# A change to a kernel

A Trainium2 kernel in Tile. Each change is traced through the code before it is run; then its result is given, and at the end why.

## The inputs

From the reference program:

~~~python
D_MODEL = 2048
BATCH = 1
SEQ = 256
DEPTH = 2
CHUNK = 64
N_MEM = 256
N_BRANCH = 4
BRANCH_WIDTH = D_MODEL // 4
HEAD_DIM = 128
N_HEADS = BRANCH_WIDTH // HEAD_DIM
IDX_HEADS = 8
IDX_DIM = 64
TOPK_MAX = 256
Q_BLOCK = 128
ROPE_BASE = 10000.0
EPS = 1e-6
W = BRANCH_WIDTH
SPLIT_SIZES = (W, W, W, W, IDX_HEADS * IDX_DIM, IDX_DIM, IDX_HEADS,
               W, W, W, W,
               W, W, W, W,
               W, W,
               N_BRANCH * D_MODEL)
IN_WIDTH = sum(SPLIT_SIZES)
kernel_name = 'hybrid_dsa_retnet_hgrn2_gated_block'
_drawn_inputs = setup_inputs
def setup_inputs(seed: int = 0) -> dict:
    key = jax.random.key(seed)
    ks = jax.random.split(key, 12)
    x = jax.random.normal(ks[0], (BATCH, SEQ, D_MODEL), jnp.float32)
    mem = jax.random.normal(ks[1], (BATCH, N_MEM, D_MODEL), jnp.float32)
    norm_g = 1.0 + 0.02 * jax.random.normal(ks[2], (DEPTH, D_MODEL), jnp.float32)
    w_in = jax.random.normal(ks[3], (DEPTH, D_MODEL, IN_WIDTH), jnp.float32) * D_MODEL ** -0.5
    qk_norm_g = 1.0 + 0.02 * jax.random.normal(ks[4], (DEPTH, 4, HEAD_DIM), jnp.float32)
    ret_norm_g = 1.0 + 0.02 * jax.random.normal(ks[5], (DEPTH, N_HEADS, HEAD_DIM), jnp.float32)
    hgrn_norm_g = 1.0 + 0.02 * jax.random.normal(ks[6], (DEPTH, N_HEADS, HEAD_DIM), jnp.float32)
    lb_logits = 0.5 * jax.random.normal(ks[7], (DEPTH, N_HEADS, HEAD_DIM), jnp.float32)
    w_mem_kv = jax.random.normal(ks[8], (DEPTH, D_MODEL, 2 * W), jnp.float32) * D_MODEL ** -0.5
    w_branch = jax.random.normal(ks[9], (DEPTH, N_BRANCH, W, D_MODEL), jnp.float32) * W ** -0.5
    w_out = jax.random.normal(ks[10], (DEPTH, D_MODEL, D_MODEL), jnp.float32) * D_MODEL ** -0.5
    return {'x': x, 'mem': mem, 'norm_g': norm_g, 'w_in': w_in, 'qk_norm_g': qk_norm_g,
            'ret_norm_g': ret_norm_g, 'hgrn_norm_g': hgrn_norm_g, 'lb_logits': lb_logits,
            'w_mem_kv': w_mem_kv, 'w_branch': w_branch, 'w_out': w_out}
def setup_inputs(seed=0):
    import zlib
    import numpy as np
    out = dict(_drawn_inputs(seed))
    spreads = {}
    factors = {'qk_norm_g': 8.0, 'ret_norm_g': 5.241, 'hgrn_norm_g': 5.611}
    for name, (base, spread) in spreads.items():
        noise = np.random.default_rng([zlib.crc32(name.encode()), seed]).standard_normal(out[name].shape)
        drawn = base * np.exp(spread * noise) if base else spread * noise
        out[name] = jnp.asarray(drawn.astype(out[name].dtype))
    for name, factor in factors.items():
        out[name] = (out[name] * factor).astype(out[name].dtype)
    return out
~~~

## The kernel

This version passes the check below.

~~~python
from collections import deque
from contextlib import ExitStack
import numpy as np
import concourse.bass as bass
import concourse.tile as tile
from concourse import mybir
from concourse._compat import with_exitstack
F32 = mybir.dt.float32
F32R = mybir.dt.float32r
U8 = mybir.dt.uint8
AF = mybir.ActivationFunctionType
OP = mybir.AluOpType
AX = mybir.AxisListType
DM, S, L, W, NH, HD, CH = 2048, 256, 2, 512, 4, 128, 64
NIH, NID, TOPK = 8, 64, 64
EPS = 1e-6
ISQ = HD ** -0.5
NEG, TAKEN, BETWEEN = -3.0e38, -3.3e38, -3.1e38
O_AQ, O_AK, O_AV, O_AZ, O_QI, O_KI = 0, 512, 1024, 1536, 2048, 2560
O_BQ, O_BK, O_BV, O_BZ = 2632, 3144, 3656, 4168
O_CF, O_CI, O_CQ, O_CZ = 4680, 5192, 5704, 6216
O_MQ, O_MZ, O_G = 6728, 7240, 7752
INW = O_G + 4 * DM
BR_ORDER = (2, 0, 3, 1)
CHUNKS = (
    [(O_CF, 512), (O_CQ, 512), (O_CI, 512), (O_CZ, 512)]
    + [(O_QI, 256), (O_QI + 256, 328), (O_AQ, 512), (O_AK, 512), (O_AV, 512), (O_AZ, 512)]
    + [(O_MQ, 512), (O_MZ, 512), (O_BQ, 512), (O_BK, 512), (O_BV, 512), (O_BZ, 512)]
    + [(O_G + n * DM + d * 512, 512) for d in range(4) for n in BR_ORDER]
)
CHUNK_AT, _o = {}, 0
for _c, _n in CHUNKS:
    CHUNK_AT[_c] = _o
    _o += DM * _n
assert _o == DM * INW
C_ID, C_D, C_COS, C_SIN, C_LEV = 0, 32, 32 + 1536, 32 + 1536 + 256, 32 + 1536 + 512
QUADS, FROM = (2, 8), (0, 1, 2, 0, 1, 0)
C_END = C_LEV + 16 + 48 * len(QUADS)
def shape_constants():
    c = np.zeros((128, C_END), np.float32)
    s = np.arange(128) % 32
    c[:, C_ID:C_ID + 32] = s[:, None] == np.arange(32)[None, :]
    log_g = np.log1p(-np.exp2(-5.0 - np.arange(NH)))
    t = np.arange(S)
    dist = np.abs(t[None, :] - t[:, None])
    seen = (t[:, None] // CH) <= (t[None, :] // CH)
    dec = np.where(seen[:, None, :], np.exp(log_g[None, :, None] * dist[:, None, :]), 0.0) * ISQ
    c[:, C_D:C_D + 1024] = dec[:128].reshape(128, 1024)
    c[:, C_D + 1024:C_D + 1536] = dec[128:, :, 128:].reshape(128, 512)
    inv = np.float32(10000.0) ** (-np.arange(0, HD, 2, dtype=np.float32) / np.float32(HD))
    ang = t.astype(np.float32)[:, None] * inv[None, :]
    cos, sin = np.cos(ang), np.sin(ang)
    for i in range(2):
        r = slice(128 * i, 128 * i + 128)
        c[:, C_COS + 128 * i:C_COS + 128 * i + 128] = np.concatenate([cos[r], cos[r]], 1)
        c[:, C_SIN + 128 * i:C_SIN + 128 * i + 128] = np.concatenate([-sin[r], sin[r]], 1)
    c[:, C_LEV:C_LEV + 16] = s[:, None] == 2 * np.arange(16)[None, :]
    for i, m in enumerate(QUADS):
        at, block = np.divmod(np.arange(48), 6 * m)
        start = 4 * m * at + m * np.array(FROM)[block // m]
        c[:, C_LEV + 16 + 48 * i:C_LEV + 64 + 48 * i] = (s[:, None] >= start) & (s[:, None] < start + m)
    return c
class Task:
    def __init__(self, steps):
        self.steps, self.done, self.value = steps, False, None
    def step(self):
        try:
            return next(self.steps) is not BLOCKED
        except StopIteration as e:
            self.done, self.value = True, e.value
            return True
BLOCKED = object()
MEM_ORDER = (
    ((0, 0), (1, 0), (0, 1), (1, 1), (0, 2), (0, 3), (1, 2), (1, 3)),
    ((0, 0), (0, 1), (0, 2), (0, 3), (1, 0), (1, 1), (1, 2), (1, 3)),
)
PAIR_ORDER = ((0, 0), (0, 1), (0, 2), (1, 0), (1, 1), (1, 2), (0, 3), (1, 3))
GEN, HL, RAW = 18, 4, 4
MOVES, STEPS, BANKS, WARM = 4, 2, 2, 9
class Stream:
    def __init__(self):
        self.loaded = self.cut = self.used = self.ticks = self.idle = self.banks = 0
        self.owed = self.due = self.sent = 0
        self.raw, self.parts, self.tasks, self.moves = deque(), deque(), [], deque()
    def add(self, steps):
        t = Task(steps)
        self.tasks.append(t)
        return t
    def rest(self, n):
        until = self.ticks + n
        while self.ticks < until:
            yield BLOCKED
    def bank(self):
        while self.banks == BANKS:
            yield BLOCKED
        self.banks += 1
    def free(self):
        self.banks -= 1
    def tick(self, part=1.0):
        self.ticks += part
        self.owed = min(self.owed + MOVES * part, MOVES)
        while self.owed >= 1 and self.moves:
            self.owed -= 1
            self.sent += 1
            self.moves.popleft()(self.sent)
    def pump(self, part):
        self.tick(part)
        self.due = min(self.due + STEPS * part, STEPS)
        for t in list(self.tasks):
            if self.due < 1:
                break
            self.due -= t.step()
            if t.done:
                self.tasks.remove(t)
    def finish(self, t):
        while not t.done:
            moved = t.step()
            if t.done:
                self.tasks.remove(t)
            elif not moved:
                ahead = self.tasks[:self.tasks.index(t)]
                if not any(u.step() for u in ahead):
                    self.tick()
                    self.idle += 1
                    assert self.idle < 1000
                self.tasks = [u for u in self.tasks if not u.done]
        return t.value
def gemm_plan(wmem, win, wbr, wout):
    p = []
    def add(src, off, n, nb=4):
        p.extend((src, off + b * 512 * n, n) for b in range(nb))
    for l in range(L):
        p.extend((wmem, (2 * l + i) * DM * 512 + b * 512 * 512, 512) for i, b in MEM_ORDER[l])
    def pair(*at):
        p.extend((src, off + b * 512 * 512, 512) for (src, off), b in ((at[i], b) for i, b in PAIR_ORDER))
    for l in range(L):
        pair(*((win, l * DM * INW + CHUNK_AT[c]) for c in (O_CF, O_CQ)))
        for c, n in CHUNKS[2:16]:
            add(win, l * DM * INW + CHUNK_AT[c], n)
        for d in range(4):
            for n in BR_ORDER:
                add(win, l * DM * INW + CHUNK_AT[O_G + n * DM + d * 512], 512)
                add(wbr, ((l * 4 + n) * 4 + d) * W * 512, 512, 1)
        pair(*((wout, (l * 4 + c) * DM * 512) for c in range(2)))
        for c in range(2, 4):
            add(wout, (l * 4 + c) * DM * 512, 512)
    return p
def wait_for(box, key):
    while key not in box:
        yield BLOCKED
    return box[key]
@with_exitstack
def trunk(ctx: ExitStack, tc: tile.TileContext, x, xt, memt, ng, qkg, hg, lbl, win, wmem, wbr, wout,
          cf, out):
    nc = tc.nc
    te, ve, ac, po, sy = nc.tensor, nc.vector, nc.scalar, nc.gpsimd, nc.sync
    cst = ctx.enter_context(tc.tile_pool(name="cst", bufs=1))
    wpool = ctx.enter_context(tc.tile_pool(name="wpool", bufs=HL))
    gen = ctx.enter_context(tc.tile_pool(name="gen", bufs=GEN))
    xtp = ctx.enter_context(tc.tile_pool(name="xtp", bufs=8))
    sml = ctx.enter_context(tc.tile_pool(name="sml", bufs=24))
    psg = ctx.enter_context(tc.tile_pool(name="psg", bufs=2, space=bass.MemoryType.PSUM))
    psb = ctx.enter_context(tc.tile_pool(name="psb", bufs=2, space=bass.MemoryType.PSUM))
    def G(shape, name, dt=F32):
        return gen.tile(shape, dt, tag="g", name=name)
    def SM(n, name):
        return sml.tile([128, n], F32, tag="s", name=name)
    def PB(name):
        return psb.tile([128, 1024], F32, tag="pb", name=name)
    def dram(t, off, pitch, n):
        return bass.AP(tensor=t.tensor, offset=t.offset + off, ap=[[pitch, 128], [1, n]])
    xs = cst.tile([128, 2, DM], F32, name="xs")
    csb = cst.tile([128, C_END], F32, name="csb")
    msb = cst.tile([128, C_END - C_LEV], U8, name="msb")
    ones = cst.tile([128, 32], F32, name="ones")
    ngs = cst.tile([128, L, 16], F32, name="ngs")
    qks = cst.tile([128, L, 4], F32, name="qks")
    hgs = cst.tile([128, 2, W], F32, name="hgs")
    lbs = cst.tile([128, L, NH], F32, name="lbs")
    nhalf = cst.tile([128, 1], F32, name="nhalf")
    ident = csb[:, C_ID:C_ID + 32]
    ve.memset(nhalf, -0.5)
    ve.memset(ones, 1.0)
    plan = gemm_plan(wmem, win, wbr, wout)
    stream = Stream()
    def load(fine=False):
        src, off, n = plan[stream.loaded]
        raw = wpool.tile([128, 4, n], F32, tag="raw", name="raw", bufs=RAW)
        stream.loaded += 1
        stream.raw.append((raw, n))
        def part(a, b):
            sy.dma_start(raw[:, a:b, :].rearrange("p k n -> p (k n)"), dram(src, off + a * n, 4 * n, (b - a) * n))
        if fine:
            return part
        part(0, 4)
    def split_weights(fine=False, then=None):
        raw, n = stream.raw[0]
        j = stream.cut % 2
        hi = wpool.tile([128, 2, n], F32R, tag="hi", name="whi")
        lo = wpool.tile([128, 2, n], F32R, tag="lo", name="wlo")
        for a, b in [(0, 1), (1, 2)] if fine else [(0, 2)]:
            r = raw[:, 2 * j + a:2 * j + b, :]
            ac.copy(hi[:, a:b, :], r)
            ve.tensor_sub(lo[:, a:b, :], r, hi[:, a:b, :].bitcast(F32))
            if then and a == 0:
                then()
        stream.parts.append((hi, lo))
        stream.cut += 1
        if j:
            stream.raw.popleft()
            if stream.loaded < len(plan):
                load()
    def gemms(lhs, outs, n, names, tail=False, order=None, then=None):
        tiles = [psg.tile([128, 2, 512], F32, tag="pg", name=name) for name in names]
        nb = len(lhs)
        for o, b in order or [(o, b) for o in range(len(outs)) for b in range(nb)]:
            if isinstance(lhs[b], Task):
                lhs[b] = stream.finish(lhs[b])
            ah, al = lhs[b]
            ps, (src, off) = tiles[o], outs[o]
            assert plan[stream.used // 2] == (src, off + b * 512 * n, n)
            for j in range(2):
                wh, wl = stream.parts.popleft()
                steps = [(k, t) for k in range(2) for t in range(2)]
                if tail and b == nb - 1 and j:
                    steps.sort(key=lambda kt: kt[1])
                for k, t in steps:
                    c = slice(t * 128, t * 128 + 128)
                    first, last = b == 0 and j == 0 and k == 0, b == nb - 1 and j == 1 and k == 1
                    te.matmul(ps[:, t, :n], ah[:, 2 * j + k, c], wh[:, k, :], start=first, stop=False)
                    te.matmul(ps[:, t, :n], ah[:, 2 * j + k, c], wl[:, k, :], start=False, stop=False)
                    te.matmul(ps[:, t, :n], al[:, 2 * j + k, c], wh[:, k, :], start=False, stop=last)
                stream.used += 1
                stream.pump(n / 512)
                if stream.cut < 2 * len(plan):
                    split_weights()
            if then and b == nb - 1:
                then[o](ps)
        return tiles
    def gemm(lhs, src, off, n, name, tail=False):
        return gemms(lhs, [(src, off)], n, [name], tail)[0]
    def split(src, pool, tag, name):
        hi = pool.tile([128, 4, 256], F32R, tag=tag, name=name + "h")
        lo = pool.tile([128, 4, 256], F32R, tag=tag, name=name + "l")
        ac.copy(hi, src)
        ve.tensor_sub(lo, src, hi.bitcast(F32))
        return hi, lo
    def split_scaled(src, g, pool, tag, name):
        hi = pool.tile([128, 4, 256], F32R, tag=tag, name=name + "h")
        lo = pool.tile([128, 4, 256], F32R, tag=tag, name=name + "l")
        for k in range(4):
            ac.activation(hi[:, k, :], src[:, k, :], AF.Copy, scale=g[:, k:k + 1])
            ve.scalar_tensor_tensor(lo[:, k, :], src[:, k, :], g[:, k:k + 1], hi.bitcast(F32)[:, k, :],
                                    op0=OP.mult, op1=OP.subtract)
        return hi, lo
    def rsq(ss, n, scale, name):
        v = SM(n, name + "v")
        ve.tensor_scalar(v, ss, scale, EPS, op0=OP.mult, op1=OP.add)
        r = SM(n, name + "r")
        po.tensor_tensor(r, v, nhalf.to_broadcast([128, n]), op=OP.pow)
        return r
    def fold(cuts, nb, name):
        inner = G([128, nb, 128], name + "i")
        at = 0
        for shape, src in cuts:
            n = int(np.prod(shape))
            part = inner[:, at:at + n, :]
            if len(shape) == 2:
                part = part.rearrange("p (a b) c -> p a b c", a=shape[0])
            ve.transpose(part, src)
            at += n
        yield from stream.rest(1)
        whole = G([128, nb, 128], name)
        def move(q, a, b):
            q.dma_start(whole[b, :, a], inner[a, :, b])
        cut = [slice(32 * i, 32 * i + 32) for i in range(4)]
        left = [(a, b) for a in cut for b in cut]
        def moved(i):
            move((po, sy)[i % 2], *left.pop())
        stream.moves.extend([moved] * 16)
        while left:
            yield BLOCKED
        yield from stream.rest(3)
        return whole
    def transposed(src, name):
        u = yield from fold([((4, 2), src.rearrange("p t (h c) -> p h t c", h=4))], 8, name)
        return u.rearrange("p (h t) c -> p h (t c)", h=4)
    def evac(ps, rs, name, n=512):
        u = G([128, 2, n], name)
        for t in range(2):
            if rs is None:
                ac.copy(u[:, t, :], ps[:, t, :n])
            else:
                ac.activation(u[:, t, :], ps[:, t, :n], AF.Copy, scale=rs[:, t:t + 1])
        return u
    def bc(a, n):
        return a[:, :, None].to_broadcast([128, a.shape[1], n])
    def normed_t(ps, rs, g, name):
        u = evac(ps, rs, name + "u")
        def turn():
            sq = G([128, 2, 512], name + "sq")
            ac.activation(sq, u, AF.Square)
            yield
            ss = SM(8, name + "ss")
            ve.reduce_sum(ss, sq.rearrange("p t (h d) -> p (t h) d", h=4), axis=AX.X)
            r = rsq(ss, 8, 1.0 / HD, name)
            yield
            qn = u.rearrange("p t (h d) -> p (t h) d", h=4)
            ve.tensor_mul(qn, qn, bc(r, HD))
            yield
            pt = yield from transposed(u, name + "pt")
            ac.activation(pt, pt, AF.Copy, scale=g)
            return pt
        return turn()
    def gate_path(ps, rs, name):
        sg = G([128, 2, 512], name + "sg")
        zs = G([128, 2, 512], name + "zs")
        for t in range(2):
            ac.activation(sg[:, t, :], ps[:, t, :], AF.Sigmoid, scale=rs[:, t:t + 1])
            ve.scalar_tensor_tensor(zs[:, t, :], ps[:, t, :], rs[:, t:t + 1], sg[:, t, :],
                                    op0=OP.mult, op1=OP.mult)
        return zs
    def branch_t(y, name):
        u = yield from transposed(y, name + "pt")
        return split(u, gen, "g", name)
    def head_norm(ps, zs, g, name):
        v = ps.rearrange("p (a d) -> p a d", a=8)
        zg = G([128, 2, 512], name + "zg")
        ve.tensor_tensor(zg, zs, g[:, None, :].to_broadcast([128, 2, W]), op=OP.mult)
        sq = G([128, 8, 128], name + "sq")
        ac.activation(sq, v, AF.Square)
        yield
        ss = SM(8, name + "ss")
        ve.reduce_sum(ss, sq, axis=AX.X)
        r = rsq(ss, 8, 1.0 / HD, name)
        yield
        y1 = G([128, 8, 128], name + "y1")
        ve.tensor_mul(y1, v, bc(r, HD))
        stream.free()
        y = G([128, 2, 512], name + "y")
        ve.tensor_tensor(y, y1.rearrange("p (t h) d -> p t (h d)", t=2), zg, op=OP.mult)
        yield
        return (yield from branch_t(y, name))
    def attend(box, names, keys, name):
        qt = yield from wait_for(box, names[0])
        kt = yield from wait_for(box, names[1])
        masks = None
        if names[4] is not None:
            masks = yield from wait_for(box, names[4])
        y = G([128, 2, 512], name + "y")
        for t in range(2):
            nk = keys[t]
            nb = nk // 128
            yield from stream.bank()
            lg = PB(f"{name}lg{t}")[:, :4 * nk].rearrange("p (h s) -> p h s", h=4)
            for h in range(4):
                te.matmul(lg[:, h, :], qt[:, h, t * 128:t * 128 + 128], kt[:, h, :nk], start=True, stop=True)
            yield
            if masks is not None:
                lm = G([128, 4, nk], f"{name}lm{t}")
                ve.tensor_add(lm, lg, masks[t][:, None, :].to_broadcast([128, 4, nk]))
                lg = lm
                stream.free()
            mx = SM(4, f"{name}mx{t}")
            ve.reduce_max(mx, lg, axis=AX.X)
            nm = SM(4, f"{name}nm{t}")
            ve.tensor_scalar(nm, mx, -ISQ, None, op0=OP.mult)
            yield
            p = G([128, 4, nk], f"{name}p{t}")
            sm = SM(4, f"{name}sm{t}")
            for h in range(4):
                ac.activation(p[:, h, :], lg[:, h, :], AF.Exp, bias=nm[:, h:h + 1], scale=ISQ,
                              accum_out=sm[:, h:h + 1])
            if masks is None:
                stream.free()
            yield
            rc = SM(4, f"{name}rc{t}")
            ve.reciprocal(rc, sm)
            pt = yield from fold([((4 * nb,), p.rearrange("p h (b s) -> p (h b) s", b=nb))], 4 * nb, f"{name}pT{t}")
            pt = pt.rearrange("p (h b) s -> p h (b s)", h=4)
            v = yield from wait_for(box, names[2])
            yield
            yield from stream.bank()
            ov = PB(f"{name}ov{t}")[:, :512].rearrange("p (h d) -> p h d", h=4)
            for h in range(4):
                for b in range(nb):
                    te.matmul(ov[:, h, :], pt[:, h, b * 128:b * 128 + 128], v[:, b, h * 128:h * 128 + 128],
                              start=b == 0, stop=b == nb - 1)
            yield
            on = G([128, 4, 128], f"{name}on{t}")
            ve.tensor_mul(on, ov, bc(rc, HD))
            stream.free()
            zs = yield from wait_for(box, names[3])
            ve.tensor_tensor(y[:, t, :], on.rearrange("p h d -> p (h d)"), zs[:, t, :], op=OP.mult)
            yield
        yield
        return (yield from branch_t(y, name))
    def selection(qi0, qi1, name):
        wv = SM(16, name + "w").rearrange("p (t h) -> p t h", t=2)
        ve.tensor_scalar(wv, qi1[:, :, 320:328], NIH ** -0.5, None, op0=OP.mult)
        kk = G([128, 2, 2, 64], name + "kk")
        ac.copy(kk, qi1[:, :, None, 256:320].to_broadcast([128, 2, 2, 64]))
        yield
        kit = yield from fold([((2,), kk.rearrange("p t a d -> p t (a d)"))], 2, name + "kt")
        kit = kit.rearrange("p t s -> p (t s)")
        qit = yield from fold([((2, 2), u[:, :, :256].rearrange("p t (b c) -> p b t c", b=2)) for u in (qi0, qi1)],
                              8, name + "qt")
        qit = qit.rearrange("p (b t) s -> p b (t s)", b=4)
        masks = []
        for t in range(2):
            nk = 128 * (t + 1)
            per = 1024 // nk
            sc = G([128, nk], f"{name}sc{t}")
            for g in range(8 // per):
                yield
                yield from stream.bank()
                ps = PB(f"{name}rp{t}{g}").rearrange("p (h s) -> p h s", h=per)
                for h in range(g * per, g * per + per):
                    j = (h % 2) * (per // 2) + (h % per) // 2
                    q = slice((h % 2) * 64, (h % 2) * 64 + 64)
                    te.matmul(ps[:, j, :], qit[q, h // 2, t * 128:t * 128 + 128], kit[q, :nk],
                              start=True, stop=True)
                rl = G([128, per, nk], f"{name}rl{t}{g}")
                ac.activation(rl, ps, AF.Relu, scale=NID ** -0.5)
                stream.free()
                for h in range(g * per, g * per + per):
                    j = (h % 2) * (per // 2) + (h % per) // 2
                    if h == 0:
                        ve.tensor_scalar(sc, rl[:, j, :], wv[:, t, h:h + 1], None, op0=OP.mult)
                    else:
                        ve.scalar_tensor_tensor(sc, rl[:, j, :], wv[:, t, h:h + 1], sc, op0=OP.mult, op1=OP.add)
            ve.memset(sc[0:64, nk - 64:nk], NEG)
            m8 = [SM(8, f"{name}m8{t}{i}") for i in range(2)]
            for i in range(TOPK // 8):
                yield
                ve.max(m8[i % 2], sc)
                ve.match_replace(sc, m8[i % 2], sc, TAKEN)
            mk = G([128, nk], f"{name}mk{t}")
            ve.tensor_scalar(mk, sc, BETWEEN, -1.0e30, op0=OP.is_gt, op1=OP.mult)
            masks.append(mk)
        return masks
    def rope_t(ps, rs, name):
        a = G([128, 2, 512], name + "a")
        b = G([128, 2, 512], name + "b")
        for t in range(2):
            pv = ps[:, t, :].rearrange("p (h d) -> p h d", h=4)
            av = a[:, t, :].rearrange("p (h d) -> p h d", h=4)
            bv = b[:, t, :].rearrange("p (h d) -> p h d", h=4)
            ct = csb[:, C_COS + 128 * t:C_COS + 128 * t + 128][:, None, :].to_broadcast([128, 4, 128])
            st = csb[:, C_SIN + 128 * t:C_SIN + 128 * t + 128][:, None, :].to_broadcast([128, 4, 128])
            ve.scalar_tensor_tensor(av, pv, rs[:, t:t + 1], ct, op0=OP.mult, op1=OP.mult)
            for lo, hi in ((0, 64), (64, 0)):
                ve.scalar_tensor_tensor(bv[:, :, lo:lo + 64], pv[:, :, hi:hi + 64], rs[:, t:t + 1],
                                        st[:, :, lo:lo + 64], op0=OP.mult, op1=OP.mult)
        ve.tensor_tensor(a, a, b, op=OP.add)
        def turn():
            yield
            return (yield from transposed(a, name + "pt"))
        return turn()
    def mix_values(blocks, v, name):
        ps = PB(name + "o").rearrange("p (t h d) -> p t h d", t=2, h=4)
        a00, a01, a11 = blocks
        for h in range(4):
            d = slice(h * 128, h * 128 + 128)
            te.matmul(ps[:, 0, h, :], a00(h), v[:, 0, d], start=True, stop=True)
        for h in range(4):
            d = slice(h * 128, h * 128 + 128)
            te.matmul(ps[:, 1, h, :], a01(h), v[:, 0, d], start=True, stop=False)
            te.matmul(ps[:, 1, h, :], a11(h), v[:, 1, d], start=False, stop=True)
        return ps.rearrange("p t h d -> p (t h d)")
    def retention_scores(qt, kt, name):
        yield from stream.bank()
        p0 = PB(name + "s0").rearrange("p (h t) -> p h t", h=4)
        for h in range(4):
            te.matmul(p0[:, h, :], kt[:, h, 0:128], qt[:, h, :], start=True, stop=True)
        s0 = G([128, 4, 256], name + "s0s")
        ve.tensor_mul(s0, p0, csb[:, C_D:C_D + 1024].rearrange("p (h t) -> p h t", h=4))
        stream.free()
        yield
        yield from stream.bank()
        p1 = PB(name + "s1")[:, :512].rearrange("p (h t) -> p h t", h=4)
        for h in range(4):
            te.matmul(p1[:, h, :], kt[:, h, 128:256], qt[:, h, 128:256], start=True, stop=True)
        s1 = G([128, 4, 128], name + "s1s")
        ve.tensor_mul(s1, p1, csb[:, C_D + 1024:C_D + 1536].rearrange("p (h t) -> p h t", h=4))
        stream.free()
        return (lambda h: s0[:, h, 0:128]), (lambda h: s0[:, h, 128:256]), (lambda h: s1[:, h, :])
    def hgrn_scores(uf, uq, lb, olb, name):
        f = yield from transposed(uf, name + "f")
        ac.activation(f, f, AF.Sigmoid)
        for h in range(4):
            ve.tensor_scalar(f[:, h, :], f[:, h, :], olb[:, h:h + 1], lb[:, h:h + 1], op0=OP.mult, op1=OP.add)
        yield
        kd = G([128, 4, 256], name + "k")
        ve.tensor_scalar(kd, f, -1.0, 1.0, op0=OP.mult, op1=OP.add)
        q0 = yield from transposed(uq, name + "q0")
        qd = G([128, 4, 256], name + "q")
        ve.tensor_mul(qd, q0, f)
        yield
        kf, qf = (u.rearrange("p h t -> p (h t)") for u in (kd, qd))
        tot = f.rearrange("p h t -> p (h t)")
        def decayed(m, tot):
            nb = 512 // m
            tv = tot.rearrange("p (b two) -> p b two", two=2)
            qv = qf.rearrange("p (b two j) -> p b two j", two=2, j=m)
            kv = kf.rearrange("p (b two j) -> p b two j", two=2, j=m)
            ve.tensor_mul(qv[:, :, 1, :], qv[:, :, 1, :], tv[:, :, 0:1].to_broadcast([128, nb, m]))
            ve.tensor_mul(kv[:, :, 0, :], kv[:, :, 0, :], tv[:, :, 1:2].to_broadcast([128, nb, m]))
            if m == 64:
                return None
            nt = G([128, nb], f"{name}T{m}")
            ve.tensor_mul(nt, tv[:, :, 0], tv[:, :, 1])
            return nt
        strips = [slice(32 * i, 32 * i + 32) for i in range(4)]
        def eight(mask, *shape):
            return mask[:, None].to_broadcast([128, 8, *shape])
        own = G([128, 1024], name + "own")
        ve.tensor_mul(own, q0.rearrange("p h t -> p (h t)"), kf)
        yield
        near = G([128, 512], name + "near")
        ve.tensor_mul(near, qf.rearrange("p (b two) -> p b two", two=2)[:, :, 1],
                      kf.rearrange("p (b two) -> p b two", two=2)[:, :, 0])
        a = G([128, 8, 128], name + "A")
        po.memset(a, 0.0)
        yield from stream.rest(2)
        yield from stream.bank()
        ps = PB(name + "dg")
        for i, st in enumerate(strips):
            te.matmul(ps[st, 0:256].rearrange("p (g t) -> p g t", g=8), ones,
                      own.rearrange("p (g i t) -> p g i t", g=8, i=4)[:, :, i, :], start=True, stop=True)
        for i, st in enumerate(strips):
            te.matmul(ps[st, 512:640].rearrange("p (g t) -> p g t", g=8), ones,
                      near.rearrange("p (g i t) -> p g i t", g=8, i=4)[:, :, i, :], start=True, stop=True)
        in32 = G([128, 8, 32], name + "in")
        ve.tensor_mul(in32, ps[:, 0:256].rearrange("p (g t) -> p g t", g=8), eight(ident, 32))
        ve.copy_predicated(in32.rearrange("p g (b two) -> p g b two", two=2)[:, :, :, 1], eight(msb[:, 0:16], 16),
                           ps[:, 512:640].rearrange("p (g b) -> p g b", g=8))
        stream.free()
        yield
        tot = decayed(1, tot)
        for i, m in enumerate(QUADS):
            n = 8 // m
            yield
            mask = msb[:, 16 + 48 * i:64 + 48 * i].rearrange("p (n x) -> p n x", n=n)
            vs = []
            for half in range(2):
                qv = qf[:, 512 * half:512 * half + 512].rearrange("p (n b j) -> p n b j", b=4, j=m)
                dv = tot.rearrange("p (h n b) -> p h n b", h=2, b=4)[:, half]
                vt = G([128, 16 * n, 6, m], f"{name}V{half}")
                ac.copy(vt[:, :, 0:3, :], qv[:, :, 1:4, :])
                ve.tensor_mul(vt[:, :, 3:5, :], qv[:, :, 2:4, :],
                              dv[:, :, 1:3, None].to_broadcast([128, 16 * n, 2, m]))
                ve.tensor_mul(vt[:, :, 5, :], vt[:, :, 4, :], dv[:, :, 1:2].to_broadcast([128, 16 * n, m]))
                vs.append(vt.rearrange("p (g n) b j -> p g (n b j)", g=4))
            yield from stream.rest(2)
            yield from stream.bank()
            ps = PB(f"{name}l{i}")[:, :384].rearrange("p (g c) -> p g c", g=8)
            for g in range(8):
                for i, st in enumerate(strips):
                    te.matmul(ps[st, g, :], kd[:, g // 2, (g % 2) * 128 + 32 * i:(g % 2) * 128 + 32 * i + 32],
                              vs[g // 4][:, g % 4, 48 * i:48 * i + 48], start=True, stop=True)
            pv = ps.rearrange("p g (n x) -> p g n x", n=n)
            av = in32.rearrange("p g (n x) -> p g n x", n=n)
            for t0, at, w in ((1, 0, 3), (2, 3, 2), (3, 5, 1)):
                ve.copy_predicated(av[:, :, :, t0 * m:], eight(mask[:, :, at * m:(at + w) * m], n, w * m),
                                   pv[:, :, :, at * m:(at + w) * m])
            stream.free()
            yield
            tot = decayed(m, tot)
            yield
            tot = decayed(2 * m, tot)
        yield
        for st in strips:
            ve.tensor_copy(a[st, :, st], in32[st])
        vs = []
        for half in range(2):
            qv = qf[:, 512 * half:512 * half + 512].rearrange("p (n b j) -> p n b j", b=4, j=32)
            dv = tot.rearrange("p (h n b) -> p h n b", h=2, b=4)[:, half]
            vt = G([128, 4, 6, 32], f"{name}V{half}")
            ac.copy(vt[:, :, 0:4:3, :], qv[:, :, 1:3, :])
            ac.copy(vt[:, :, 5, :], qv[:, :, 3, :])
            ve.tensor_mul(vt[:, :, 1:5:3, :], qv[:, :, 2:4, :], dv[:, :, 1:3, None].to_broadcast([128, 4, 2, 32]))
            ve.tensor_mul(vt[:, :, 2, :], vt[:, :, 4, :], dv[:, :, 1:2].to_broadcast([128, 4, 32]))
            vs.append(vt.rearrange("p g b j -> p g (b j)"))
        yield from stream.rest(2)
        yield from stream.bank()
        ps = PB(name + "l2").rearrange("p (g t) -> p g t", g=8)
        for g in range(8):
            for i, (c, w) in enumerate(((0, 96), (96, 64), (160, 32))):
                te.matmul(ps[strips[i], g, 128 - w:], kd[:, g // 2, (g % 2) * 128 + 32 * i:(g % 2) * 128 + 32 * i + 32],
                          vs[g // 4][:, g % 4, c:c + w], start=True, stop=True)
        for i, w in enumerate((96, 64, 32)):
            ac.copy(a[strips[i], :, 128 - w:], ps[strips[i], :, 128 - w:])
        stream.free()
        yield
        tot = decayed(32, tot)
        yield
        decayed(64, tot)
        yield from stream.rest(3)
        yield from stream.bank()
        ps = PB(name + "x")[:, :512].rearrange("p (h t) -> p h t", h=4)
        for h in range(4):
            te.matmul(ps[:, h, :], kd[:, h, 0:128], qd[:, h, 128:256], start=True, stop=True)
        ax = G([128, 4, 128], name + "AX")
        ac.copy(ax, ps)
        stream.free()
        return (lambda h: a[:, 2 * h, :]), (lambda h: ax[:, h, :]), (lambda h: a[:, 2 * h + 1, :])
    def split_pieces(hi, lo, raw, cuts):
        for k0, k1 in cuts:
            ac.copy(hi[:, k0:k1, :], raw[:, k0:k1, :])
            ve.tensor_sub(lo[:, k0:k1, :], raw[:, k0:k1, :], hi[:, k0:k1, :].bitcast(F32))
    def split_later(raw, after, name):
        yield from stream.rest(after)
        return split(raw, gen, "g", name)
    warm = G([128, 128], "warm")
    ve.memset(warm, 0.0)
    heat = PB("heat")
    for i in range(WARM):
        te.matmul(heat[:, :128], warm, warm, start=True, stop=True)
    memr = [G([128, 4, 256], "memr") for b in range(4)]
    ac.dma_start(memr[0][:, 0:1, :], memt[:, 0:1, :])
    for i in range(2):
        part = load(True)
        for k in range(4):
            part(k, k + 1)
            if i == 0 and k in (1, 2):
                sy.dma_start(memr[0][:, k:2 * k, :], memt[:, k:2 * k, :])
    sy.dma_start(memr[1], memt[:, 4:8, :])
    load()
    load()
    for b in (2, 3):
        sy.dma_start(memr[b], memt[:, 4 * b:4 * b + 4, :])
    hi = G([128, 4, 256], "memh", F32R)
    lo = G([128, 4, 256], "meml", F32R)
    ve.tensor_copy(hi[:, 0:1, :], memr[0][:, 0:1, :])
    def rest_of_pair():
        ve.tensor_sub(lo[:, 0:1, :], memr[0][:, 0:1, :], hi[:, 0:1, :].bitcast(F32))
        split_pieces(hi, lo, memr[0], [(1, 2)])
    split_weights(True, rest_of_pair)
    split_pieces(hi, lo, memr[0], [(2, 4)])
    for i in range(3):
        split_weights(True)
    memx = [(hi, lo)] + [stream.add(split_later(memr[b], 3 * b - 2, "mem")) for b in range(1, 4)]
    box = {}
    def keep(key, steps):
        box[key] = yield from steps
    def first_constants():
        yield from stream.rest(1)
        sy.dma_start(ngs, ng)
        sy.dma_start(csb[:, :C_D], cf[:, :C_D])
        yield from stream.rest(2)
        sy.dma_start(qks, qkg)
        sy.dma_start(lbs, lbl)
    def first_turned(b):
        yield from stream.rest(3 + 4 * b)
        raw = G([128, 4, 256], "xr")
        sy.dma_start(raw, xt[:, 4 * b:4 * b + 4, :])
        yield from stream.rest(7)
        return split_scaled(raw, ngs[:, 0, 4 * b:4 * b + 4], xtp, "xt", f"x0{b}")
    ssq0 = SM(8, "ssq0")
    def first_squares(c):
        yield from stream.rest(19 + 2 * c)
        sy.dma_start(xs[:, :, c * 512:c * 512 + 512], x[:, :, c * 512:c * 512 + 512])
        yield from stream.rest(7)
        for t in range(2):
            sq = G([128, 512], "xsq")
            ac.activation(sq, xs[:, t, c * 512:c * 512 + 512], AF.Square,
                          accum_out=ssq0[:, t * 4 + c:t * 4 + c + 1])
    def last_constants():
        yield from stream.rest(27)
        sy.dma_start(csb[:, C_D:], cf[:, C_D:])
        yield from stream.rest(7)
        po.tensor_copy(msb, csb[:, C_LEV:C_END])
        lower_bounds()
    lbv = cst.tile([128, L, NH], F32, name="lbv")
    olb = cst.tile([128, L, NH], F32, name="olb")
    def lower_bounds():
        mx, e, sm = SM(4, "lbm"), SM(8, "lbe").rearrange("p (l h) -> p l h", l=2), SM(4, "lbsum")
        ve.tensor_max(mx, lbs[:, 0, :], lbs[:, 1, :])
        for l in range(L):
            ve.tensor_sub(e[:, l, :], lbs[:, l, :], mx)
        ac.activation(e, e, AF.Exp)
        ve.tensor_add(sm, e[:, 0, :], e[:, 1, :])
        ve.reciprocal(sm, sm)
        for l in range(L):
            ve.tensor_mul(e[:, l, :], e[:, l, :], sm)
        ve.tensor_sub(lbv[:, 0, :], e[:, 0, :], e[:, 0, :])
        ve.tensor_add(sm, e[:, 0, :], e[:, 1, :])
        ve.tensor_sub(lbv[:, 1, :], sm, e[:, 0, :])
        ve.tensor_scalar(olb, lbv, -1.0, 1.0, op0=OP.mult, op1=OP.add)
    def rms(ssq, l):
        s2 = SM(2, f"ss{l}")
        ve.reduce_sum(s2, ssq.rearrange("p (t c) -> p t c", t=2), axis=AX.X)
        return rsq(s2, 2, 1.0 / DM, f"rs{l}")
    def scale_of(ssq, ready, l):
        while not all(t.done for t in ready):
            yield BLOCKED
        return rms(ssq, l)
    stream.add(first_constants())
    xh = [stream.add(first_turned(b)) for b in range(4)]
    rs = stream.add(scale_of(ssq0, [stream.add(first_squares(c)) for c in range(4)], 0))
    stream.add(last_constants())
    for l in range(L):
        def keys_of(ps, l=l):
            stream.add(keep(f"mk{l}", normed_t(ps, None, qks[:, l, 3:4], f"mk{l}")))
        def values_of(ps, l=l):
            box[f"mv{l}"] = evac(ps, None, f"mv{l}")
        gemms(memx, [(wmem, (2 * l + i) * DM * 512) for i in range(2)], 512, ["mk", "mv"], order=MEM_ORDER[l],
              then=[keys_of, values_of])
    for l in range(L):
        sy.dma_start(hgs.rearrange("p a b -> p (a b)"), hg[l].partition_broadcast(128))
        def proj(c0, n=512, name="u"):
            return gemm(xh, win, l * DM * INW + CHUNK_AT[c0], n, name)
        def key(n, l=l):
            return f"{n}{l}"
        def mixed(scores, v, z, g, name):
            sc = yield from wait_for(box, key(scores))
            vt = yield from wait_for(box, key(v))
            zs = yield from wait_for(box, key(z))
            yield
            yield from stream.bank()
            return (yield from head_norm(mix_values(sc, vt, name), zs, g, name + "n"))
        def retain():
            q = yield from wait_for(box, key("bq"))
            k = yield from wait_for(box, key("bk"))
            return (yield from retention_scores(q, k, "b"))
        br = {}
        early = []
        def scaled(name, l=l):
            def take(ps):
                if isinstance(early[0], Task):
                    early[0] = stream.finish(early[0])
                early.append(evac(ps, early[0], name))
            return take
        early.append(rs)
        gemms(xh, [(win, l * DM * INW + CHUNK_AT[c]) for c in (O_CF, O_CQ)], 512, ["u", "u"], order=PAIR_ORDER,
              then=[scaled("uf"), scaled("uq")])
        rs, uf, uq = early
        stream.add(keep(key("cs"), hgrn_scores(uf, uq, lbv[:, l, :], olb[:, l, :], "c")))
        br[2] = stream.add(mixed("cs", "ci", "cz", hgs[:, 1, :], "c"))
        box[key("ci")] = evac(proj(O_CI), rs, "ci")
        box[key("cz")] = gate_path(proj(O_CZ), rs, "cz")
        qi0 = evac(proj(O_QI, 256), rs, "qi0", 256)
        qi1 = evac(proj(O_QI + 256, 328), rs, "qi1", 328)
        stream.add(keep(key("ix"), selection(qi0, qi1, "ix")))
        stream.add(keep(key("aq"), normed_t(proj(O_AQ), rs, qks[:, l, 0:1], "aq")))
        stream.add(keep(key("ak"), normed_t(proj(O_AK), rs, qks[:, l, 1:2], "ak")))
        br[0] = stream.add(attend(box, [key(n) for n in ("aq", "ak", "av", "az", "ix")], (128, 256), "a"))
        box[key("av")] = evac(proj(O_AV), rs, "av")
        box[key("az")] = gate_path(proj(O_AZ), rs, "az")
        stream.add(keep(key("mq"), normed_t(proj(O_MQ), rs, qks[:, l, 2:3], "mq")))
        br[3] = stream.add(attend(box, [key("mq"), f"mk{l}", f"mv{l}", key("mz"), None], (256, 256), "m"))
        box[key("mz")] = gate_path(proj(O_MZ), rs, "mz")
        stream.add(keep(key("bq"), rope_t(proj(O_BQ), rs, "bq")))
        stream.add(keep(key("bk"), rope_t(proj(O_BK), rs, "bk")))
        stream.add(keep(key("bs"), retain()))
        br[1] = stream.add(mixed("bs", "bv", "bz", hgs[:, 0, :], "b"))
        box[key("bv")] = evac(proj(O_BV), rs, "bv")
        box[key("bz")] = gate_path(proj(O_BZ), rs, "bz")
        def merged(acc, d):
            u = yield from transposed(acc, "mgp")
            return split(u, gen, "g", f"mg{d}")
        mg = []
        for d in range(4):
            acc = G([128, 2, 512], f"acc{d}")
            for i, n in enumerate(BR_ORDER):
                pg = proj(O_G + n * DM + d * 512)
                gt = G([128, 2, 512], "gate")
                for t in range(2):
                    ac.activation(gt[:, t, :], pg[:, t, :], AF.Sigmoid, scale=rs[:, t:t + 1])
                if isinstance(br[n], Task):
                    br[n] = stream.finish(br[n])
                pb = gemm([br[n]], wbr, ((l * 4 + n) * 4 + d) * W * 512, 512, "bw")
                if i == 0:
                    ve.tensor_mul(acc, pb, gt)
                else:
                    ve.tensor_mul(gt, pb, gt)
                    ve.tensor_tensor(acc, acc, gt, op=OP.add)
            mg.append(stream.add(merged(acc, d)))
        def turned(c, xc, nssq, l=l):
            u = yield from transposed(xc, "xp")
            r = split_scaled(u, ngs[:, l + 1, 4 * c:4 * c + 4], xtp, "xt", f"x1{c}")
            for t in range(2):
                sq = G([128, 512], "xsq")
                ac.activation(sq, xc[:, t, :], AF.Square, accum_out=nssq[:, t * 4 + c:t * 4 + c + 1])
            return r
        if l + 1 < L:
            nssq = SM(8, "ssq1")
        nx = []
        def added(c, l=l):
            def take(ps):
                for t in range(2):
                    xc = xs[:, t, c * 512:c * 512 + 512]
                    ve.tensor_add(xc, ps[:, t, :], xc)
                    if l == L - 1:
                        sy.dma_start(out[:, t, c * 512:c * 512 + 512], xc)
                if l + 1 < L:
                    nx.append(stream.add(turned(c, xs[:, :, c * 512:c * 512 + 512], nssq)))
            return take
        wo = [(wout, (l * 4 + c) * DM * 512) for c in range(4)]
        gemms(mg, wo[:2], 512, ["wo", "wo"], order=PAIR_ORDER, then=[added(0), added(1)])
        for c in (2, 3):
            added(c)(gemm(mg, *wo[c], 512, "wo", tail=l == L - 1 and c == 3))
        if l + 1 < L:
            xh, rs = nx, stream.add(scale_of(nssq, list(nx), 1))
def _cols(w, chunks):
    parts = [w[:, c:c + n].reshape(-1, 4, 128, n).transpose(0, 2, 1, 3).reshape(-1) for c, n in chunks]
    return np.concatenate(parts)
def _layout(inputs):
    a = {k: np.asarray(v) for k, v in inputs.items()}
    flat = [(c, 512) for c in range(0, DM, 512)]
    x = a["x"][0]
    r = {
        "x": x.reshape(2, 128, DM).transpose(1, 0, 2),
        "xt": x.T.reshape(16, 128, S).transpose(1, 0, 2),
        "memt": a["mem"][0].T.reshape(16, 128, S).transpose(1, 0, 2),
        "ng": a["norm_g"].reshape(L, 16, 128).transpose(2, 0, 1),
        "qkg": a["qk_norm_g"].transpose(2, 0, 1),
        "hg": np.stack([a["ret_norm_g"].reshape(L, W), a["hgrn_norm_g"].reshape(L, W)], 1).reshape(L, 2 * W),
        "lbl": a["lb_logits"].transpose(2, 0, 1),
        "win": np.concatenate([_cols(a["w_in"][l], CHUNKS) for l in range(L)]),
        "wmem": np.concatenate([_cols(a["w_mem_kv"][l], flat[:2]) for l in range(L)]),
        "wbr": np.concatenate([_cols(a["w_branch"][l, n], flat) for l in range(L) for n in range(4)]),
        "wout": np.concatenate([_cols(a["w_out"][l], flat) for l in range(L)]),
    }
    r["cf"] = shape_constants()
    return {k: np.ascontiguousarray(v) for k, v in r.items()}
def kernel(**inputs):
    import concourse.bacc as bacc
    from concourse.bass_utils import run_bass_kernel_spmd
    nc = bacc.Bacc("TRN2", target_bir_lowering=False, num_devices=1)
    arrays, args = {}, []
    for name, v in _layout(inputs).items():
        arrays[f"in_{name}"] = v
        args.append(nc.dram_tensor(f"in_{name}", v.shape, mybir.dt.from_np(v.dtype), kind="ExternalInput").ap())
    args.append(nc.dram_tensor("out_0", (128, 2, DM), F32, kind="ExternalOutput").ap())
    with tile.TileContext(nc, schedule_with_timeline_sim=True) as tc:
        with tc.manual_schedule(engines=None):
            trunk(tc, *args)
    r = run_bass_kernel_spmd(nc, [arrays], core_ids=[0])
    got = r.results[0]["out_0"]
    return np.ascontiguousarray(got.transpose(1, 0, 2)).reshape(1, S, DM)
~~~

## The check

Each version is built for the chip and then run in the instruction-level simulator with its race detector on. The run must end, and the outputs must be finite and agree with the reference within bounds. A version can fail by a data race, a semaphore race, a deadlock, NaN or inf, wrong values, a read of memory that it has not written, or a refusal by the build. The simulator fills memory that was never written with NaN and refuses most reads of bytes that still belong to an earlier tile. Tile gives a tile its slot at its first write; tiles of one tag take their slots in the order in which the code first writes them, while other ready work may be reordered; a deadlock over slots is found when the kernel is built.

## Change 1, to the kernel above

~~~diff
--- before.py
+++ after.py
@@ -295,7 +295,25 @@
         return u
     def bc(a, n):
         return a[:, :, None].to_broadcast([128, a.shape[1], n])
-    def normed_t(ps, rs, g, name):
+    def halved(pt, name, g, whole, parts):
+        hi = G([128, 4, parts.stop - parts.start], name + "hi", F32R)
+        lo = G([128, 4, parts.stop - parts.start], name + "lo", F32R)
+        if g is None:
+            ac.copy(hi, pt[:, :, parts])
+        else:
+            ac.activation(hi, pt[:, :, parts], AF.Copy, scale=g)
+        yield
+        if g is None:
+            ve.tensor_sub(lo, pt[:, :, parts], hi.bitcast(F32))
+            return pt, hi, lo
+        ve.scalar_tensor_tensor(lo, pt[:, :, parts], g, hi.bitcast(F32), op0=OP.mult, op1=OP.subtract)
+        if whole is not None:
+            ac.activation(pt[:, :, whole], pt[:, :, whole], AF.Copy, scale=g)
+        return pt, hi, lo
+    def triple(out, w, x):
+        for i, (a, b) in enumerate(((0, 0), (0, 1), (1, 0))):
+            te.matmul(out, w[a], x[b], start=i == 0, stop=i == 2)
+    def normed_t(ps, rs, g, name, *cuts):
         u = evac(ps, rs, name + "u")
         def turn():
             sq = G([128, 2, 512], name + "sq")
@@ -309,8 +327,7 @@
             ve.tensor_mul(qn, qn, bc(r, HD))
             yield
             pt = yield from transposed(u, name + "pt")
-            ac.activation(pt, pt, AF.Copy, scale=g)
-            return pt
+            return (yield from halved(pt, name, g, *cuts))
         return turn()
     def gate_path(ps, rs, name):
         sg = G([128, 2, 512], name + "sg")
@@ -354,7 +371,12 @@
             yield from stream.bank()
             lg = PB(f"{name}lg{t}")[:, :4 * nk].rearrange("p (h s) -> p h s", h=4)
             for h in range(4):
-                te.matmul(lg[:, h, :], qt[:, h, t * 128:t * 128 + 128], kt[:, h, :nk], start=True, stop=True)
+                if nk == 128:
+                    te.matmul(lg[:, h, :], qt[0][:, h, t * 128:t * 128 + 128], kt[0][:, h, :nk], start=True, stop=True)
+                else:
+                    c = t * 128 + 128 - S
+                    c = slice(c + qt[1].shape[2] - 128, c + qt[1].shape[2])
+                    triple(lg[:, h, :], [u[:, h, c] for u in qt[1:]], [u[:, h, :] for u in kt[1:]])
             yield
             if masks is not None:
                 lm = G([128, 4, nk], f"{name}lm{t}")
@@ -439,7 +461,7 @@
             ve.tensor_scalar(mk, sc, BETWEEN, -1.0e30, op0=OP.is_gt, op1=OP.mult)
             masks.append(mk)
         return masks
-    def rope_t(ps, rs, name):
+    def rope_t(ps, rs, name, n):
         a = G([128, 2, 512], name + "a")
         b = G([128, 2, 512], name + "b")
         for t in range(2):
@@ -455,7 +477,8 @@
         ve.tensor_tensor(a, a, b, op=OP.add)
         def turn():
             yield
-            return (yield from transposed(a, name + "pt"))
+            pt = yield from transposed(a, name + "pt")
+            return (yield from halved(pt, name, None, None, slice(0, n)))
         return turn()
     def mix_values(blocks, v, name):
         ps = PB(name + "o").rearrange("p (t h d) -> p t h d", t=2, h=4)
@@ -472,7 +495,7 @@
         yield from stream.bank()
         p0 = PB(name + "s0").rearrange("p (h t) -> p h t", h=4)
         for h in range(4):
-            te.matmul(p0[:, h, :], kt[:, h, 0:128], qt[:, h, :], start=True, stop=True)
+            triple(p0[:, h, :], [u[:, h, :] for u in kt[1:]], [u[:, h, :] for u in qt[1:]])
         s0 = G([128, 4, 256], name + "s0s")
         ve.tensor_mul(s0, p0, csb[:, C_D:C_D + 1024].rearrange("p (h t) -> p h t", h=4))
         stream.free()
@@ -480,7 +503,7 @@
         yield from stream.bank()
         p1 = PB(name + "s1")[:, :512].rearrange("p (h t) -> p h t", h=4)
         for h in range(4):
-            te.matmul(p1[:, h, :], kt[:, h, 128:256], qt[:, h, 128:256], start=True, stop=True)
+            te.matmul(p1[:, h, :], kt[0][:, h, 128:256], qt[0][:, h, 128:256], start=True, stop=True)
         s1 = G([128, 4, 128], name + "s1s")
         ve.tensor_mul(s1, p1, csb[:, C_D + 1024:C_D + 1536].rearrange("p (h t) -> p h t", h=4))
         stream.free()
@@ -702,7 +725,7 @@
     stream.add(last_constants())
     for l in range(L):
         def keys_of(ps, l=l):
-            stream.add(keep(f"mk{l}", normed_t(ps, None, qks[:, l, 3:4], f"mk{l}")))
+            stream.add(keep(f"mk{l}", normed_t(ps, None, qks[:, l, 3:4], f"mk{l}", None, slice(0, 256))))
         def values_of(ps, l=l):
             box[f"mv{l}"] = evac(ps, None, f"mv{l}")
         gemms(memx, [(wmem, (2 * l + i) * DM * 512) for i in range(2)], 512, ["mk", "mv"], order=MEM_ORDER[l],
@@ -743,16 +766,16 @@
         qi0 = evac(proj(O_QI, 256), rs, "qi0", 256)
         qi1 = evac(proj(O_QI + 256, 328), rs, "qi1", 328)
         stream.add(keep(key("ix"), selection(qi0, qi1, "ix")))
-        stream.add(keep(key("aq"), normed_t(proj(O_AQ), rs, qks[:, l, 0:1], "aq")))
-        stream.add(keep(key("ak"), normed_t(proj(O_AK), rs, qks[:, l, 1:2], "ak")))
+        stream.add(keep(key("aq"), normed_t(proj(O_AQ), rs, qks[:, l, 0:1], "aq", slice(0, 128), slice(128, 256))))
+        stream.add(keep(key("ak"), normed_t(proj(O_AK), rs, qks[:, l, 1:2], "ak", slice(0, 128), slice(0, 256))))
         br[0] = stream.add(attend(box, [key(n) for n in ("aq", "ak", "av", "az", "ix")], (128, 256), "a"))
         box[key("av")] = evac(proj(O_AV), rs, "av")
         box[key("az")] = gate_path(proj(O_AZ), rs, "az")
-        stream.add(keep(key("mq"), normed_t(proj(O_MQ), rs, qks[:, l, 2:3], "mq")))
+        stream.add(keep(key("mq"), normed_t(proj(O_MQ), rs, qks[:, l, 2:3], "mq", None, slice(0, 256))))
         br[3] = stream.add(attend(box, [key("mq"), f"mk{l}", f"mv{l}", key("mz"), None], (256, 256), "m"))
         box[key("mz")] = gate_path(proj(O_MZ), rs, "mz")
-        stream.add(keep(key("bq"), rope_t(proj(O_BQ), rs, "bq")))
-        stream.add(keep(key("bk"), rope_t(proj(O_BK), rs, "bk")))
+        stream.add(keep(key("bq"), rope_t(proj(O_BQ), rs, "bq", 256)))
+        stream.add(keep(key("bk"), rope_t(proj(O_BK), rs, "bk", 128)))
         stream.add(keep(key("bs"), retain()))
         br[1] = stream.add(mixed("bs", "bv", "bz", hgs[:, 0, :], "b"))
         box[key("bv")] = evac(proj(O_BV), rs, "bv")
~~~

### Trace

1. The hunks in order.
- `halved` and `triple` are new. `halved` allocates two tiles with `G`, tag "g" of pool `gen` (`GEN = 18` slots). `triple` issues three accumulating matmuls.
- `normed_t` ends in `halved` and returns (pt, hi, lo).
- `attend` uses `qt[0]`, `kt[0]` when nk == 128, otherwise a triple over hi/lo.
- `rope_t` takes n and ends in `halved`.
- `retention_scores` uses triples for p0 and the fp32 tiles for p1.
- The callers of mk, aq, ak, mq, bq and bk pass slices. `GEN` stays 18.

2. Operand rules. hi and lo are F32R, written by `ac.copy`, `ac.activation` and a vector op, like the existing `split`. Each `triple` pairs F32R with F32R, and its first matmul starts with `start=i == 0`. Each lg head region is 256 columns and no two heads' groups are open together, since h's three matmuls finish before h+1's. A later start clears the bits of the bank but not the data, and the finished group does not need its bits. The accumulation is sound.

3. Slices. For aq, `parts` is 128..256, so hi has 128 columns. At t=1, c = 128 + 128 - 256 = 0, then slice(0 + 128 - 128, 128) = 0..128, which is queries 128..255. For mq with 256 columns: t=0 gives c = -128, slice(0, 128); t=1 gives slice(128, 256). Both are right. For ak, hi covers 0..256 and matches nk = 256.

4. Scaling by g. For aq and ak, hi = round(g·pt), lo = g·pt - hi, and only then is pt[0:128] scaled in place. For ak the lo instruction reads pt before that write, in code order, and Tile orders the write after the read; for aq lo reads columns 128..256 and the write covers 0..128, so they share no bytes. attend at t=0 reads pt columns 0..128, which are scaled. For mk and mq, `whole` is None, and pt is never read again because both key counts are 256. For rope, p1 reads pt columns 128..256 of both tensors unscaled, as before; bk's hi covers 0..128, which is what p0 needs. The values hold.

5. Slots remain. Every `G` tile takes one of 18 slots regardless of its size. What do the new tiles add? mk0 and mk1 each go from one long-lived tile to two (hi, lo). aq and ak go from one to three until t=0's logits, then two. mq goes from one to two. bq and bk go from one to three until p0's triples. Does the total exceed 18 in code order?

6. Standing tiles at the start of layer 0. The memory gemms of both layers run before the layer loop. `keys_of` adds the mk tasks and `values_of` stores mv. Standing are mk0 hi, lo, mv0, mk1 hi, lo, mv1: 6 tiles (4 before the change). mk0 and mv0 are last read by attend "m"; mk1 and mv1 only in layer 1.

7. Task clock, with tick 0 at the end of the uf/uq pair. A 512-wide projection is 4·2 = 8 pumps, 8 ticks. ci ends at 8, cz at 16, qi0 at 20, qi1 about 25, aq 33, ak 41, av 49, az 57, mq 65. A fold costs about 1 rest tick, then 16 moves at 4 per tick, then rest(3): about 8 ticks. hgrn_scores: f fold returns about tick 9, q0 fold about 18, own 19, near and a 20, diagonal matmuls 22, first QUADS vt tiles 24 with matmuls at 26, second vt tiles about 29 with matmuls about 31.

8. Count at about tick 29 to 31. hgrn holds kd, qd, a, in32, tot and the two vt tiles: 7. ci and cz: 2. selection was added about tick 25 and holds qi0 and qi1 (both last read by the second fold, about tick 34): 2. Its first fold has inner and whole while the moves run: 2. Standing: 6. The sum is 19, where the earlier code had 17. This point depends on tick estimates by one or two, so a second place is counted.

9. Second place, tick 62 on. selection reaches 16 top-k yields plus two folds, so the masks arrive near 61. br2 (branch "c") ends near 54 and holds hi, lo until the gate phase. At attend "a", after t=0's logits free both pt tiles: standing 6, aq hi/lo 2, ak hi/lo 2, second mask 1, av and az 2, br2 2 = 15. The t=0 fold of p needs inner and whole together: 17.

10. At about tick 65 the mq projection is evacuated by `u = evac(ps, rs, name + "u")`, and `sq = G(...)` follows while u lives: 18, then 19. None of the long-lived tiles in the count can be released first. aq and ak hi/lo are read by t=1's `triple`, which the code writes after the t=0 fold. mk0 is read after mq is ready. mk1 is a layer away. br2 is read by a gemm after bz. Before the change the same point had at most 12 + 2 + 2 = 16, so it fitted.

11. Could reordering rescue it? First writes of one tag follow code order, and the releases needed come from instructions later in the code which depend on, or queue behind, the tile that has no slot. `manual_schedule` also keeps the written order. Slots can therefore run out with every holder waiting on later work. The mq hi/lo tiles and the `gate_path` sg and zs of mz at tick 73 add further pressure.

12. Space. No pool grows and each hi/lo is at most 4 KiB, the present slot size, so no space refusal follows.

13. Weighing. The arithmetic, slices, dtypes and accumulation groups close. The slot count does not: two separate places reach 19 or more against 18, both from long-lived hi/lo tiles with `GEN = 18` unchanged. The forecast is a deadlock over slots of tag "g", found when the kernel is built. The doubt that remains is in the tick estimates.

Verdict before the run: it deadlocks (chance of passing: 7 in 100).

### Result

The version deadlocked.

~~~text
DeadlockException: Deadlock detected!
Tile azzs_2755 (needed by I-2757, InstTensorScalarPtr from kernel.py::337) is waiting for a slot of tag 'g' of pool 'gen' (bufs=18); all of that tag's slots are held by akhi_2725, aklo_2726, akpt_2469, aqhi_2492, aqlo_2493, aqpt_2227, av_2549, azsg_2754, cnh_2615, cnl_2616, ixmk0_2643, ixsc1_2645, mk0hi_671, mk0lo_672, mk1hi_974, mk1lo_975, mv0_496, mv1_858.
Tile raw_2797 (needed by I-2798, InstDMACopy from kernel.py::192) is waiting for a slot of tag 'raw' (without tag= or offset=, a tile's tag is its name) of pool 'wpool' (bufs=4); all of that tag's slots are held by raw_2597, raw_2650, raw_2709, raw_2752.
If the tiles on a line above must be live at the same time, raise bufs= for their tag or give some of them another tag.
  line 860, in kernel: with tile.TileContext(nc, schedule_with_timeline_sim=True) as tc:
~~~

## Trying a fix

The first line of the message stops at `azzs`, the `zs` of `gate_path` for az, with all 18 slots of "g" held. That is one projection before the place in steps 9 and 10. `ixsc1` is still held, so selection is unfinished and `attend` has read neither `akpt` nor `aqpt`. `halved` makes ak and aq three tiles each and mk0 and mk1 two each: ten holders where there were four, so 18 instead of 12. Their readers come later in code order. The raw line likely follows from the stall. A repair must keep hi and lo out of "g" and short-lived. Splitting inside `triple`, per head, does that for bq, bk and mq too. Raising `GEN` by the six missing slots needs 24 KiB, and about 9 KiB remain.

~~~diff
--- before.py
+++ after.py
@@ -296,23 +296,13 @@
     def bc(a, n):
         return a[:, :, None].to_broadcast([128, a.shape[1], n])
-    def halved(pt, name, g, whole, parts):
-        hi = G([128, 4, parts.stop - parts.start], name + "hi", F32R)
-        lo = G([128, 4, parts.stop - parts.start], name + "lo", F32R)
-        if g is None:
-            ac.copy(hi, pt[:, :, parts])
-        else:
-            ac.activation(hi, pt[:, :, parts], AF.Copy, scale=g)
-        yield
-        if g is None:
-            ve.tensor_sub(lo, pt[:, :, parts], hi.bitcast(F32))
-            return pt, hi, lo
-        ve.scalar_tensor_tensor(lo, pt[:, :, parts], g, hi.bitcast(F32), op0=OP.mult, op1=OP.subtract)
-        if whole is not None:
-            ac.activation(pt[:, :, whole], pt[:, :, whole], AF.Copy, scale=g)
-        return pt, hi, lo
     def triple(out, w, x):
+        n, m = w.shape[1], x.shape[1]
+        cut = gen.tile([128, 2, n + m], F32R, tag="cut", name="cut", bufs=2)
+        for u, c in ((w, slice(0, n)), (x, slice(n, n + m))):
+            ac.copy(cut[:, 0, c], u)
+            ve.tensor_sub(cut[:, 1, c], u, cut[:, 0, c].bitcast(F32))
         for i, (a, b) in enumerate(((0, 0), (0, 1), (1, 0))):
-            te.matmul(out, w[a], x[b], start=i == 0, stop=i == 2)
-    def normed_t(ps, rs, g, name, *cuts):
+            te.matmul(out, cut[:, a, 0:n], cut[:, b, n:n + m], start=i == 0, stop=i == 2)
+    def normed_t(ps, rs, g, name):
         u = evac(ps, rs, name + "u")
         def turn():
@@ -328,5 +318,6 @@
             yield
             pt = yield from transposed(u, name + "pt")
-            return (yield from halved(pt, name, g, *cuts))
+            ac.activation(pt, pt, AF.Copy, scale=g)
+            return pt
         return turn()
     def gate_path(ps, rs, name):
@@ -373,9 +364,7 @@
             for h in range(4):
                 if nk == 128:
-                    te.matmul(lg[:, h, :], qt[0][:, h, t * 128:t * 128 + 128], kt[0][:, h, :nk], start=True, stop=True)
+                    te.matmul(lg[:, h, :], qt[:, h, t * 128:t * 128 + 128], kt[:, h, :nk], start=True, stop=True)
                 else:
-                    c = t * 128 + 128 - S
-                    c = slice(c + qt[1].shape[2] - 128, c + qt[1].shape[2])
-                    triple(lg[:, h, :], [u[:, h, c] for u in qt[1:]], [u[:, h, :] for u in kt[1:]])
+                    triple(lg[:, h, :], qt[:, h, t * 128:t * 128 + 128], kt[:, h, :nk])
             yield
             if masks is not None:
@@ -462,5 +451,5 @@
             masks.append(mk)
         return masks
-    def rope_t(ps, rs, name, n):
+    def rope_t(ps, rs, name):
         a = G([128, 2, 512], name + "a")
         b = G([128, 2, 512], name + "b")
@@ -478,6 +467,5 @@
         def turn():
             yield
-            pt = yield from transposed(a, name + "pt")
-            return (yield from halved(pt, name, None, None, slice(0, n)))
+            return (yield from transposed(a, name + "pt"))
         return turn()
     def mix_values(blocks, v, name):
@@ -496,5 +484,5 @@
         p0 = PB(name + "s0").rearrange("p (h t) -> p h t", h=4)
         for h in range(4):
-            triple(p0[:, h, :], [u[:, h, :] for u in kt[1:]], [u[:, h, :] for u in qt[1:]])
+            triple(p0[:, h, :], kt[:, h, 0:128], qt[:, h, :])
         s0 = G([128, 4, 256], name + "s0s")
         ve.tensor_mul(s0, p0, csb[:, C_D:C_D + 1024].rearrange("p (h t) -> p h t", h=4))
@@ -504,5 +492,5 @@
         p1 = PB(name + "s1")[:, :512].rearrange("p (h t) -> p h t", h=4)
         for h in range(4):
-            te.matmul(p1[:, h, :], kt[0][:, h, 128:256], qt[0][:, h, 128:256], start=True, stop=True)
+            te.matmul(p1[:, h, :], kt[:, h, 128:256], qt[:, h, 128:256], start=True, stop=True)
         s1 = G([128, 4, 128], name + "s1s")
         ve.tensor_mul(s1, p1, csb[:, C_D + 1024:C_D + 1536].rearrange("p (h t) -> p h t", h=4))
@@ -726,5 +714,5 @@
     for l in range(L):
         def keys_of(ps, l=l):
-            stream.add(keep(f"mk{l}", normed_t(ps, None, qks[:, l, 3:4], f"mk{l}", None, slice(0, 256))))
+            stream.add(keep(f"mk{l}", normed_t(ps, None, qks[:, l, 3:4], f"mk{l}")))
         def values_of(ps, l=l):
             box[f"mv{l}"] = evac(ps, None, f"mv{l}")
@@ -767,14 +755,14 @@
         qi1 = evac(proj(O_QI + 256, 328), rs, "qi1", 328)
         stream.add(keep(key("ix"), selection(qi0, qi1, "ix")))
-        stream.add(keep(key("aq"), normed_t(proj(O_AQ), rs, qks[:, l, 0:1], "aq", slice(0, 128), slice(128, 256))))
-        stream.add(keep(key("ak"), normed_t(proj(O_AK), rs, qks[:, l, 1:2], "ak", slice(0, 128), slice(0, 256))))
+        stream.add(keep(key("aq"), normed_t(proj(O_AQ), rs, qks[:, l, 0:1], "aq")))
+        stream.add(keep(key("ak"), normed_t(proj(O_AK), rs, qks[:, l, 1:2], "ak")))
         br[0] = stream.add(attend(box, [key(n) for n in ("aq", "ak", "av", "az", "ix")], (128, 256), "a"))
         box[key("av")] = evac(proj(O_AV), rs, "av")
         box[key("az")] = gate_path(proj(O_AZ), rs, "az")
-        stream.add(keep(key("mq"), normed_t(proj(O_MQ), rs, qks[:, l, 2:3], "mq", None, slice(0, 256))))
+        stream.add(keep(key("mq"), normed_t(proj(O_MQ), rs, qks[:, l, 2:3], "mq")))
         br[3] = stream.add(attend(box, [key("mq"), f"mk{l}", f"mv{l}", key("mz"), None], (256, 256), "m"))
         box[key("mz")] = gate_path(proj(O_MZ), rs, "mz")
-        stream.add(keep(key("bq"), rope_t(proj(O_BQ), rs, "bq", 256)))
-        stream.add(keep(key("bk"), rope_t(proj(O_BK), rs, "bk", 128)))
+        stream.add(keep(key("bq"), rope_t(proj(O_BQ), rs, "bq")))
+        stream.add(keep(key("bk"), rope_t(proj(O_BK), rs, "bk")))
         stream.add(keep(key("bs"), retain()))
         br[1] = stream.add(mixed("bs", "bv", "bz", hgs[:, 0, :], "b"))
~~~

Tag "g" now gets exactly the tiles and last readers of the kernel that passed, in the same task steps, so 18 slots suffice. Each `cut` is read only by the three matmuls written next, so two slots cannot deadlock. A `cut` is 2 · 384 · 4 = 3072 bytes; two add 6 KiB to about 199 KiB, within the usable 208. Remaining risks are that space total and the small rounding change of the three-term product, which the deadlock kept from being tested. Chance of passing: 88 in 100.

The patched version passed the check.

The run confirms the cure in the check; the patched version was not run on a chip. It keeps the three-term product but gives up splitting ahead of the logits. Attend "m" splits its keys for each t. "the six missing slots" counts added tiles; one tile was refused. "last readers of the kernel that passed" fails for aq, ak, mk and mq, now last read by the splits. "A repair must" is too strong: any repair that leaves a slot of "g" free when one is due could serve. "read only by the three matmuls" omits `ve.tensor_sub`.

## Why change 1 failed

Tiles of one tag are first written in code order, so a tile cannot get its slot when the release of every holder waits on work that depends on that tile or queues behind it. That rule decides the case. Before the change, aq, ak and the memory keys each waited for their logits as one fp32 tile that the matmuls read directly, which left `gate_path` slots for both its tiles.

On a chip. The build stops while the instructions are being ordered, so no program exists and nothing reaches a chip.

The trace in hindsight. The forecast was right, by step 5's cause: long-lived hi/lo tiles against 18 slots. The place was wrong. Step 9 has attend "a" past its t=0 logits before trouble; the build stopped earlier, with the masks unfinished. Step 10 names the mq evacuation, "about tick 65"; the refused tile belongs to the earlier az gate. Step 8's "The sum is 19" likewise did not stop the build: ak, av and azsg got slots later. Step 8's "where the earlier code had 17" and step 10's "12 + 2 + 2 = 16" rest on estimated ticks. Step 13's "two separate places" repeats steps 8 and 10. Step 1 says that the callers of bq and bk pass slices; they pass a width, 256 and 128. The result settles step 11's doubt: no order rescued the build. The patched version passes with `GEN = 18` unchanged.

To carry over. When a change adds tiles to a shared tag or keeps them live longer, such as a split into hi and lo moved to the producer, count the tag's live tiles against `bufs` at each first write. Where they fill it, ask whether any of them can be released without work that waits on that write.
